# A change to a kernel

A Trainium2 kernel in Tile. Each change is traced through the code before it is run; then its result is given, and at the end why.

## The inputs

From the reference program:

~~~python
D_MODEL = 1024
BATCH = 1
SEQ = 256
DEPTH = 1
CHUNK = 64
N_META = 16
D_MIX = D_MODEL
A_WIDTH = D_MIX // 2
A_HEAD_DIM = 64
A_HEADS = A_WIDTH // (2 * A_HEAD_DIM)
B_WIDTH = D_MIX - A_WIDTH
B_KEY_DIM = 128
B_VAL_DIM = 128
B_HEADS = B_WIDTH // B_VAL_DIM
ROPE_THETA = 10000.0
Q_BLOCK = 128
A_QK = A_HEADS * 2 * A_HEAD_DIM
A_V = A_HEADS * 2 * A_HEAD_DIM
B_QF = B_HEADS * B_KEY_DIM
B_IG = B_HEADS * B_VAL_DIM
IN_SPLITS = (A_QK, A_QK, A_V, B_QF, B_QF, B_IG, B_IG)
D_IN = A_QK * 2 + A_V + B_QF * 2 + B_IG * 2
N_EXPERTS = 32
TOP_K = 4
D_EXPERT = D_MODEL
SWIGLU_ALPHA = 1.702
SWIGLU_LIMIT = 7.0
EXPERT_BLOCK = 256
DEEPNORM_ALPHA = (2 * DEPTH) ** 0.25
DEEPNORM_BETA = (8 * DEPTH) ** -0.25
LN_EPS = 1e-5
RMS_EPS = 1e-5
kernel_name = 'hybrid_diffattn_hgrn2_moe_block'
_drawn_inputs = setup_inputs
def setup_inputs(seed: int = 0) -> dict:
    key = jax.random.key(seed)
    ks = jax.random.split(key, 24)
    f32 = jnp.float32
    nrm = lambda k, s: jax.random.normal(k, s, f32)
    return {
        'x': nrm(ks[0], (BATCH, SEQ, D_MODEL)),
        'meta_tokens': nrm(ks[1], (N_META, D_MODEL)),
        'ln_emb_g': 1.0 + 0.02 * nrm(ks[2], (D_MODEL,)),
        'ln_emb_b': 0.02 * nrm(ks[3], (D_MODEL,)),
        'w_in': nrm(ks[4], (DEPTH, D_MODEL, D_IN)) * D_MODEL ** -0.5,
        'lambda_q1': 0.1 * nrm(ks[5], (DEPTH, A_HEAD_DIM)),
        'lambda_k1': 0.1 * nrm(ks[6], (DEPTH, A_HEAD_DIM)),
        'lambda_q2': 0.1 * nrm(ks[7], (DEPTH, A_HEAD_DIM)),
        'lambda_k2': 0.1 * nrm(ks[8], (DEPTH, A_HEAD_DIM)),
        'subln_g': 1.0 + 0.02 * nrm(ks[9], (DEPTH, 2 * A_HEAD_DIM)),
        'hgrn_lb_table': 0.5 * nrm(ks[10], (DEPTH + 1, B_QF)),
        'hgrn_norm_g': 1.0 + 0.02 * nrm(ks[11], (DEPTH, B_VAL_DIM)),
        'w_out': nrm(ks[12], (DEPTH, D_MIX, D_MODEL)) * (D_MIX ** -0.5) * DEEPNORM_BETA,
        'ln1_g': 1.0 + 0.02 * nrm(ks[13], (DEPTH, D_MODEL)),
        'ln1_b': 0.02 * nrm(ks[14], (DEPTH, D_MODEL)),
        'w_router': nrm(ks[15], (DEPTH, D_MODEL, N_EXPERTS)) * D_MODEL ** -0.5,
        'b_router': 0.01 * nrm(ks[16], (DEPTH, N_EXPERTS)),
        'w_gate_up': nrm(ks[17], (DEPTH, N_EXPERTS, D_MODEL, 2 * D_EXPERT)) * D_MODEL ** -0.5,
        'b_gate_up': 0.01 * nrm(ks[18], (DEPTH, N_EXPERTS, 2 * D_EXPERT)),
        'w_down': nrm(ks[19], (DEPTH, N_EXPERTS, D_EXPERT, D_MODEL)) * (D_EXPERT ** -0.5) * DEEPNORM_BETA,
        'b_down': 0.01 * nrm(ks[20], (DEPTH, N_EXPERTS, D_MODEL)),
        'ln2_g': 1.0 + 0.02 * nrm(ks[21], (DEPTH, D_MODEL)),
        'ln2_b': 0.02 * nrm(ks[22], (DEPTH, D_MODEL)),
    }
def setup_inputs(seed=0):
    import zlib
    import numpy as np
    out = dict(_drawn_inputs(seed))
    spreads = {}
    factors = {'lambda_q1': 8.0,
     'subln_g': 3.368,
     'hgrn_lb_table': 2.848,
     'hgrn_norm_g': 4.573,
     'b_router': 3.047,
     'b_gate_up': 8.0,
     'b_down': 8.0,
     'ln2_g': 2.745,
     'ln2_b': 2.828}
    for name, (base, spread) in spreads.items():
        noise = np.random.default_rng([zlib.crc32(name.encode()), seed]).standard_normal(out[name].shape)
        drawn = base * np.exp(spread * noise) if base else spread * noise
        out[name] = jnp.asarray(drawn.astype(out[name].dtype))
    for name, factor in factors.items():
        out[name] = (out[name] * factor).astype(out[name].dtype)
    return out
~~~

## The kernel

This version passes the check below. Parts that the changes do not touch are left out, as marked.

~~~python
import math
from contextlib import ExitStack
import numpy as np
import concourse.bacc as bacc
import concourse.bass as bass
import concourse.tile as tile
from concourse import mybir
from concourse.bass_utils import run_bass_kernel_spmd
F32 = mybir.dt.float32
F32R = mybir.dt.float32r
I32 = mybir.dt.int32
U32 = mybir.dt.uint32
AF = mybir.ActivationFunctionType
OP = mybir.AluOpType
PSUM = mybir.MemoryType.PSUM if hasattr(mybir, "MemoryType") else bass.MemoryType.PSUM
P = 128
D = 1024
T = 256
NM = 16
L = T + NM
NE = 32
SL = 64
KT = D // P
ALPHA = 2.0 ** 0.25
LAM0 = 0.8 - 0.6 * math.exp(0.0)
EPS = 1e-5
RING, RAW, SPL, T1, T4 = 6, 4, 3, 9, 4
PIECES = ([j for m in range(4) for j in (16 + m, 12 + m)] + [20, 21, 22, 23, 24, 25, 26, 27]
          + [j for m in range(4) for j in (m, 4 + m)] + [8, 9, 10, 11])
HEADS = [4, 5, 6, 7, 0, 1, 2, 3]
C_ID, C_TRI, C_ONE, C_IOTA, C_IOTA1 = 0, 128, 256, 384, 416
C_KC = C_IOTA1 + P
C_KR, C_GRP, C_SEL = C_KC + 2, C_KC + 2 + NE, C_KC + 4 + NE
C_CAP = C_SEL + 2 * 2
NC_CONST = C_CAP + NE
E_ROT, E_COS = 0, 128
E_SIN, E_MSK = E_COS + L, E_COS + 2 * L
NC_MIX = E_MSK + 5 * 64
V_EG, V_EB, V_SUB, V_HN, V_LB, V_LAM, V_G1, V_B1 = 0, 8, 16, 17, 18, 26, 30, 38
NC_VEC, NC_VEC0 = 46, 16
STEPS = """
both 0, pad 0
split 3, prefetch 1, split 4
project 2, fold 0, split 5
project 3
project 4, fold 1, split 6, split 7
project 5
project 6, split 8, split 9
project 7
project 8, diagonal, split 10
project 9, lam, split 11, values_b 0, split 12, level 0
project 10, prefetch 1, level 1, values_b 2
project 11, split 13, level 2
project 12, level 3, values_b 3
project 13, split 14, level 4, split 15
project 14, level 5, values_b 1, split 16
project 15, level 6
project 16, level 7, split 17, split 18
project 17, meta, residual, split 19
project 18, rope_k 0, split 20, out_b 1
project 19, split 21, rope_q 0, out_b 0, rope_q 1, out_b 2, split 22
project 20, split 23, norm 5, norm 4, rope_k 1, out_b 3, pad 1
project 21, rope_q 2, norm 6, scores 0 0
project 22, norm 7, rope_k 2, prefetch 1
project 23, scores 0 1, split 24, split 25, scores 1 0
project 24, turn 0 0, rope_k 3, scores 1 1, turn 0 1, split 26, split 27
project 25, turn 1 0, scores 2 0, rope_q 3
project 26, turn 1 1, begin 0, scores 2 1, values_a 0, split 28
project 27, values_a 2, out_a 0, scores 3 0, begin 1, turn 2 0, values_a 1, mix 0 0, split 29, out_a 1, scores 3 1
turn 3 0, split 30, turn 2 1, mix 0 1, norm 0, values_a 3, out_a 2, mix 0 2, norm 1, turn 3 1, mix 1 0, split 31
mix 1 1, prefetch 3, norm 2, mix 1 2, out_a 3, mix 1 3, split 32, mix 0 3, norm 3, split 33, split 34, mix 1 4
mix 0 4, split 35, close, prefetch 1, mix 0 5, mix 1 5, mix 0 6, mix 0 7, mix 1 6
"""
NS = 2
UNITS = [(64, (0, 1)), (32, (28, 29, 30, 31)), (128, (2,)), (64, (18, 19)), (64, (16, 17)), (64, (14, 15)), (64, (12, 13)),
         (64, (5,)), (64, (10, 11)), (128, (3,)), (64, (8, 9)), (32, (24, 25, 26, 27)), (128, (4,)),
         (32, (20, 21, 22, 23)), (64, (6, 7))]
def constants():
    c = np.zeros((P, NC_CONST), np.float32)
    i = np.arange(P)
    c[:, C_ID:C_ID + P] = np.eye(P)
    c[:, C_TRI:C_TRI + P] = i[:, None] < i[None, :]
    c[:, C_ONE:C_ONE + P] = 1.0
    c[:, C_IOTA:C_IOTA + NE] = np.arange(NE)
    c[:, C_IOTA1:C_IOTA1 + P] = np.arange(1, P + 1)
    e = np.arange(NE)
    key = np.where(e < NS, 1e6 - e, NE - 1 - e)
    c[:, C_KC] = key[i % NE]
    c[:, C_KC + 1] = 6 * (i % NE)
    c[:, C_KR:C_KR + NE] = key
    for j in range(2):
        c[:, C_GRP + j] = i // NE % 2 == j
        for r in range(NS):
            c[:, C_SEL + j * NS + r] = (i // NE % 2 == j) & (i % NE == r)
    for w, unit in UNITS:
        c[:, C_CAP + np.array(unit)] = w
    x = np.zeros((P, NC_MIX), np.float32)
    rot = np.zeros((P, P), np.float32)
    for m in range(2):
        for j in range(32):
            rot[m * 64 + j, m * 64 + 32 + j] = -1.0
            rot[m * 64 + 32 + j, m * 64 + j] = 1.0
    x[:, E_ROT:E_ROT + P] = rot.T
    pos = np.arange(L, dtype=np.float32)
    inv = (1.0 / (np.float32(10000.0) ** (np.arange(0, 64, 2, dtype=np.float32) / np.float32(64)))).astype(np.float32)
    ang = (pos[:, None] * inv[None, :]).astype(np.float32)
    ang = np.concatenate([ang, ang, ang, ang], axis=1).T
    x[:, E_COS:E_COS + L] = np.cos(ang)
    x[:, E_SIN:E_SIN + L] = np.sin(ang)
    for lv, m in enumerate((1, 2, 4, 8, 16)):
        tt = np.arange(P).reshape(-1, 2, m)[:, 1].reshape(-1)
        x[:, E_MSK + lv * 64:E_MSK + lv * 64 + 64] = (
            (i[:, None] // (2 * m) == tt[None, :] // (2 * m)) & ((i[:, None] // m) % 2 == 0))
    return c, x
def build(ctx, tc, x, meta, consts_d, mixc_d, vecs_d, rows_d, win_d, wout_d, wr_d, br_d, bgu_d, bdn_d, wexp_d, out):
    nc = tc.nc
    cpool = ctx.enter_context(tc.tile_pool(name="cpool", bufs=1))
    small = ctx.enter_context(tc.tile_pool(name="small", bufs=2))
    ps = ctx.enter_context(tc.tile_pool(name="ps", bufs=2, space=bass.MemoryType.PSUM))
# ... lines 120 to 122 left out
    wpool = wst.enter_context(tc.tile_pool(name="wpool", bufs=1, side="right"))
    rawst = ExitStack()
    pool = rawst.enter_context(tc.tile_pool(name="pro", bufs=1, side="right"))
    ring = ctx.enter_context(tc.tile_pool(name="ring", bufs=RING))
    def slot(name):
        return ring.tile([P, 4096], F32, name=name, tag="w")
    c4, c1, c2, c3 = (slot("c%d" % i) for i in range(4))
    def bank(tag):
        return ps.tile([P, 512], F32, name="ps_" + tag, tag=tag, bufs=4 if tag == "s" else 2)
    def t1(name, shape=(P, L), dt=F32):
        return cpool.tile(list(shape), dt, name=name, tag="t1", bufs=T1)
    def t4(name, shape=(P, D), dt=F32):
        return cpool.tile(list(shape), dt, name=name, tag="t4", bufs=T4)
    h = cpool.tile([P, 2, D], F32, name="h")
    con = cpool.tile([P, NC_CONST], F32, name="con")
    vec = cpool.tile([P, NC_VEC], F32, name="vec")
    mixc = pool.tile([P, NC_MIX], F32, name="mixc")
# ... lines 140 to 142 left out
    def fetch(i):
        t = pool.tile([P, 1024], F32, name="wraw", tag="raw", bufs=RAW)
        nc.sync.dma_start(t, win_d[i] if i < 28 else wout_d[i - 28])
        wraw[i] = t
    parts = {}
    def split(i):
        raw = wraw.pop(i)
        hi = wpool.tile([P, 1024], F32R, name="whi", tag="hi", bufs=SPL)
        lo = wpool.tile([P, 1024], F32R, name="wlo", tag="lo", bufs=SPL)
        nc.scalar.copy(hi, raw)
        nc.vector.tensor_tensor(lo, raw, hi.bitcast(F32), op=OP.subtract)
        parts[i] = (hi, lo)
        if i + RAW < 36:
            fetch(i + RAW)
    epst = cpool.tile([P, 1], F32, name="epst")
    nc.vector.memset(epst, EPS)
    warm = small.tile([P, 1], F32, name="warm", bufs=1)
    nc.scalar.activation(warm, epst, AF.Sqrt)
    nc.sync.dma_start(hm, meta)
    for a in range(2):
        for c in range(2):
            nc.sync.dma_start(h[:, a, c * 512:(c + 1) * 512], xv[:, a, c * 512:(c + 1) * 512])
    nc.scalar.dma_start(con[:, 0:P], consts_d[:, 0:P])
    nc.scalar.dma_start(vec[:, 0:NC_VEC0], vecs_d[:, 0:NC_VEC0])
    ident = con[:, C_ID:C_ID + P]
    ones = con[:, C_ONE:C_ONE + P]
    for i in range(RAW):
        fetch(i)
    wr = cpool.tile([P, KT, NE], F32, name="wr")
    br = cpool.tile([1, NE], F32, name="br")
    brb = cpool.tile([P, NE], F32, name="brb")
    bgu = cpool.tile([P, 2, 512], F32R, name="bgu")
# ... lines 175 to 177 left out
    def row_bcast(r, name):
        t = pool.tile([P, D], F32, name=name, tag="raw", bufs=RAW)
        nc.sync.dma_start(t, bass.AP(tensor=rows_d.tensor, offset=rows_d.offset + r * D, ap=[[0, P], [1, D]]))
        return t
    def ln_stats(src, n, nm):
        st = small.tile([P, 2, 6], F32, name="st_" + nm, tag="st", bufs=3)
        for c in range(2):
            nc.vector.bn_stats(st[:n, c, :], src[:, c * 512:(c + 1) * 512])
        mv = small.tile([P, 2], F32, name="mv_" + nm, tag="mv", bufs=3)
        nc.vector.bn_aggr(mv[:n], st[:n])
        sd = small.tile([P, 1], F32, name="sd_" + nm, tag="sd", bufs=3)
        nc.scalar.activation(sd[:n], mv[:n, 1:2], AF.Sqrt, bias=epst[:n], scale=1.0)
        rs = small.tile([P, 1], F32, name="rs_" + nm, tag="rs", bufs=3)
        nc.vector.reciprocal(rs[:n], sd[:n])
        return mv[:n, 0:1], rs[:n]
    hH = c1[:, 0:KT * L].bitcast(F32R).rearrange("p (k t) -> p k t", k=KT)
    hL7 = pool.tile([P, L], F32R, name="hL7")
# ... lines 195 to 198 left out
    def keep_busy(dst, n):
        for _ in range(n):
            nc.tensor.matmul(dst, ident, ident, start=True, stop=True)
    keep_busy(tb[7][:, 384:512], 9)
    for src, n, c0, more in ((hm[:, :], NM, 0, 2), (h[:, 0, :], P, NM, 5), (h[:, 1, :], P, NM + P, 4)):
        mu, rs = ln_stats(src, n, "e")
        if c0 > NM:
            nmr = small.tile([P, 1], F32, name="nmr")
# ... lines 207 to 220 left out
    lb = cpool.tile([P, 4], F32, name="lb")
    olb = cpool.tile([P, 4], F32, name="olb")
    nlam = cpool.tile([P, 1], F32, name="nlam")
    sub8 = cpool.tile([P, 1], F32, name="sub8")
    def bounds():
        nc.sync.dma_start(vec[:, NC_VEC0:], vecs_d[:, NC_VEC0:])
        lbd = small.tile([P, 4], F32, name="lbd", bufs=1)
        nc.vector.tensor_tensor(lbd, vec[:, V_LB:V_LB + 4], vec[:, V_LB + 4:V_LB + 8], op=OP.subtract)
        nc.scalar.activation(lb, lbd, AF.Sigmoid)
        nc.vector.tensor_scalar(olb, lb, -1.0, 1.0, op0=OP.mult, op1=OP.add)
        nc.vector.tensor_scalar(sub8, vec[:, V_SUB:V_SUB + 1], 1.0 - LAM0, None, op0=OP.mult)
    def lam():
        lp = small.tile([64, 2], F32, name="lp", bufs=1)
        nc.vector.tensor_tensor(lp, vec[0:64, V_LAM:V_LAM + 2], vec[0:64, V_LAM + 2:V_LAM + 4], op=OP.mult)
        b = bank("g")
        nc.tensor.matmul(b[:, 0:2], ones[0:64, :], lp, start=True, stop=True)
        le = small.tile([P, 2], F32, name="le", bufs=1)
        nc.scalar.activation(le, b[:, 0:2], AF.Exp)
        nc.vector.scalar_tensor_tensor(nlam, le[:, 1:2], -LAM0, le[:, 0:1], op0=OP.add, op1=OP.subtract)
    def router_fold(half):
        b = bank("g")
        if half == 0:
# ... lines 243 to 260 left out
    def residual():
        eg, eb = row_bcast(0, "eg"), row_bcast(1, "eb")
        for a in range(2):
            nc.vector.tensor_tensor(h[:, a, :], h[:, a, :], eg, op=OP.mult)
            nc.vector.tensor_tensor(h[:, a, :], h[:, a, :], eb, op=OP.add)
    rc, rings = [0], []
    def chunk(src, parts=1):
# ... lines 268 to 270 left out
        if i == RING + 1:
            t = cpool.tile([P, 4096], F32, name="wchunk", tag="yacc")
        elif j < RING:
            t = ring.tile([P, 4096], F32, name="wchunk", tag="w")
        else:
            t = rings[0 if j == RING else 1].tile([P, 4096], F32, name="wchunk", tag="w")
# ... lines 277 to 279 left out
        return t
    def project(i, n, post):
        whi, wlo = parts.pop(i)
        b = bank("pj")
        for k in range(KT):
            ks = slice(k * P, (k + 1) * P)
            for j, (w, v) in enumerate(((whi, hH[:, k]), (whi, hL[k]), (wlo, hH[:, k]))):
                nc.tensor.matmul(b[:, 0:n], w[:, ks], v[:, L - n:L], start=(k == 0 and j == 0),
                                 stop=(k == KT - 1 and j == 2))
        post(b[:, 0:n])
    def both(i):
        bs = []
        for q in range(2):
            bs.append((bank("g" if q else "pj"), parts.pop(i + q)) + posts[i + q])
        for k in range(KT):
            ks = slice(k * P, (k + 1) * P)
            for b, (whi, wlo), n, _ in bs:
                for j, (w, v) in enumerate(((whi, hH[:, k]), (whi, hL[k]), (wlo, hH[:, k]))):
                    nc.tensor.matmul(b[:, 0:n], w[:, ks], v[:, L - n:L], start=(k == 0 and j == 0),
                                     stop=(k == KT - 1 and j == 2))
        for b, _, n, post in bs:
            post(b[:, 0:n])
    def part(c, o, n, rows=P):
        return c[0:rows, o:o + n]
# ... lines 304 to 306 left out
    Tns = [part(c3, 3584, 512), pool.tile([P, 256], F32, name="Tn1")]
    Tmns = [pool.tile([P, 32], F32, name="Tmn%d" % i) for i in range(2)]
    Tm = pool.tile([P, 4, NM], F32, name="Tm")
    Km = pool.tile([P, 4, NM], F32, name="Km")
# ... lines 311 to 313 left out
    vmt = pool.tile([P, 512], F32, name="vm")
# ... lines 315 to 323 left out
    turn = {}
    def pad(i):
        if i == 0:
            nc.gpsimd.memset(part(c4, 1024, 1024), 0.0)
            nc.gpsimd.memset(vmt, 0.0)
        else:
            nc.gpsimd.memset(part(c3, 3424, 512), 0.0)
    def take(bufs, key):
        turn[key] = turn.get(key, -1) + 1
        return bufs[turn[key] % len(bufs)]
    yHL = cpool.tile([P, 2, 8, T], F32R, name="yHL", tag="yacc")
    yH, yL = yHL[:, 0], yHL[:, 1]
    def post_f(m):
        def post(b):
            s, s2 = t1("sgf"), t1("sgn")
            nc.scalar.activation(s, b, AF.Sigmoid)
            nc.scalar.activation(s2, b, AF.Sigmoid, scale=-1.0)
            lo, hi = olb[:, m:m + 1], lb[:, m:m + 1]
            nc.vector.tensor_scalar(Tm[:, m, :], s[:, 0:NM], lo, hi, op0=OP.mult, op1=OP.add)
            nc.vector.tensor_scalar(Tx[:, m, :], s[:, NM:L], lo, hi, op0=OP.mult, op1=OP.add)
            nc.vector.tensor_scalar(Km[:, m, :], s2[:, 0:NM], lo, None, op0=OP.mult)
            nc.vector.tensor_scalar(Kx[:, m, :], s2[:, NM:L], lo, None, op0=OP.mult)
        return post
    def post_q(m):
        def post(b):
            s = t1("sgq")
            nc.scalar.activation(s[:, 0:T], b, AF.Sigmoid)
            nc.vector.scalar_tensor_tensor(Qx[:, m, :], b, float(P) ** -0.5, s[:, 0:T], op0=OP.mult, op1=OP.mult)
        return post
    def post_g(m):
        def post(b):
            s = t1("sgg")
            nc.scalar.activation(s[:, 0:T], b, AF.Sigmoid)
            nc.vector.tensor_tensor(sg[:, m, :], b, s[:, 0:T], op=OP.mult)
        return post
    st = {}
    def hg_diag():
        for c in range(2):
            b = bank("s")
            for j in range(4):
                i = c * 4 + j
                nc.tensor.matmul(b[:, j * P:(j + 1) * P], Kx[:, i // 2, (i % 2) * P:(i % 2 + 1) * P],
                                 Qx[:, i // 2, (i % 2) * P:(i % 2 + 1) * P], start=True, stop=True)
            nc.vector.tensor_tensor(ATd.rearrange("p h a t -> p (h a) t")[:, c * 4:(c + 1) * 4, :],
                                    b.rearrange("p (i t) -> p i t", t=P),
                                    ident[:, None, :].to_broadcast([P, 4, P]), op=OP.mult)
        nc.vector.tensor_tensor(Qf, Qf, Tf, op=OP.mult)
        st["T"], st["Tm"] = Tf, Tm.rearrange("p h t -> p (h t)")
    def hg_level(lv):
# ... lines 373 to 379 left out
        if m <= 64:
            for i in range(8):
                n0 = i * (64 // m)
                nc.tensor.matmul(b[:, i * 64:(i + 1) * 64], Kf[:, i * P:(i + 1) * P],
                                 Qv[:, n0:n0 + 64 // m, 1, :], start=True, stop=True)
        else:
            for hh in range(4):
                nc.tensor.matmul(b[:, hh * P:(hh + 1) * P], Kx[:, hh, 0:P], Qx[:, hh, P:T], start=True, stop=True)
        Tv = st["T"].rearrange("p (n u) -> p n u", u=2)
        nc.vector.tensor_tensor(Qv[:, :, 1, :], Qv[:, :, 1, :], Tv[:, :, 0:1].to_broadcast([P, nb, m]), op=OP.mult)
        if m <= 64:
            nc.vector.tensor_tensor(Kv[:, :, 0, :], Kv[:, :, 0, :], Tv[:, :, 1:2].to_broadcast([P, nb, m]), op=OP.mult)
            Tn = Tns[lv % 2][:, 0:nb]
            nc.vector.tensor_tensor(Tn, Tv[:, :, 0], Tv[:, :, 1], op=OP.mult)
            st["T"] = Tn
        bv = b.rearrange("p (i t) -> p i t", t=64)
        if m <= 16:
            msk = mixc[:, E_MSK + lv * 64:E_MSK + (lv + 1) * 64].bitcast(I32)
            dst = ATv.rearrange("p i (n u m) -> p i n u m", u=2, m=m)[:, :, :, 1, :]
            nc.vector.copy_predicated(
                dst, msk.rearrange("p (n m) -> p n m", m=m)[:, None, :, :].to_broadcast([P, 8, 64 // m, m]),
                bv.rearrange("p i (n m) -> p i n m", m=m))
        elif m <= 64:
# ... lines 403 to 407 left out
        if m <= 8:
            nbm = 64 // (2 * m)
            Kmv = Kmf.rearrange("p (n u m) -> p n u m", u=2, m=m)
            Tmv = st["Tm"].rearrange("p (n u) -> p n u", u=2)
            nc.gpsimd.tensor_tensor(Kmv[:, :, 0, :], Kmv[:, :, 0, :], Tmv[:, :, 1:2].to_broadcast([P, nbm, m]), op=OP.mult)
            Tn = Tmns[lv % 2][:, 0:nbm]
            nc.gpsimd.tensor_tensor(Tn, Tmv[:, :, 0], Tmv[:, :, 1], op=OP.mult)
            st["Tm"] = Tn
    def hg_meta():
        for c in range(2):
            b = bank("s")
            for j in range(2):
                nc.tensor.matmul(b[0:NM, j * T:(j + 1) * T], Km[:, 2 * c + j, :], Qx[:, 2 * c + j, :],
                                 start=True, stop=True)
            nc.scalar.copy(ATm[0:NM, 2 * c:2 * c + 2, :].rearrange("p h t -> p (h t)"), b[0:NM])
    def post_v(nm, m):
        def post(b):
            s = take(vts, "vt")
            nc.scalar.copy(s, b)
            vals[nm, m] = s
        return post
    def v_turn(nm, m):
        vx, vm = vals[nm]
        s = vals.pop((nm, m))
        c = bank("g")
        nc.tensor.transpose(c[0:NM, 0:P], s[:, 0:NM], ident)
        for a in range(2):
            nc.tensor.transpose(c[:, P + a * P:2 * P + a * P], s[:, NM + a * P:NM + (a + 1) * P], ident)
        nc.vector.tensor_copy(vm[0:NM, m * P:(m + 1) * P], c[0:NM, 0:P])
        nc.vector.tensor_copy(vx[:, :, m * P:(m + 1) * P], c[:, P:3 * P].rearrange("p (a t) -> p a t", a=2))
    rp = {}
    def post_r(key, n):
        def post(b):
            s = take(rss, "rs")
            nc.scalar.copy(s[:, 0:n], b)
            rp[key] = s
        return post
    def rope(key, dst, m, n):
        s = rp.pop(key)
        c = bank("g")
        nc.tensor.matmul(c[:, 0:n], mixc[:, E_ROT:E_ROT + P], s[:, 0:n], start=True, stop=True)
        t = t1("rt")
        nc.vector.tensor_tensor(t[:, 0:n], c[:, 0:n], mixc[:, E_SIN + L - n:E_SIN + L], op=OP.mult)
        nc.vector.tensor_tensor(s[:, 0:n], s[:, 0:n], mixc[:, E_COS + L - n:E_COS + L], op=OP.mult)
        nc.vector.tensor_tensor(dst[:, m, :], s[:, 0:n], t[:, 0:n], op=OP.add)
    os = {}
    def square(row, o):
        ss = small.tile([P, 2], F32, name="ss", bufs=3)
        for a in range(2):
            sq = t1("sq")
            nc.scalar.activation(sq[:, 0:P], o[:, a, :], AF.Square, accum_out=ss[:, a:a + 1])
        os[row] = (o, ss)
    def fin(row):
        o, ss = os.pop(row)
        nc.scalar.activation(ss, ss, AF.Sqrt, bias=epst, scale=1.0 / P)
        nc.vector.reciprocal(ss, ss)
        yt = t1("yt")[:, 0:T].rearrange("p (a v) -> p a v", a=2)
        nc.vector.tensor_tensor(yt, o, ss[:, :, None].to_broadcast([P, 2, P]), op=OP.mult)
        c = bank("g")[:, 0:T]
        for a in range(2):
# ... lines 468 to 478 left out
    def scores(hh, a):
        nk = NM + P * (a + 1)
        sc = [bank("s")[:, 0:nk] for m in range(2)]
        for m in range(2):
            nc.tensor.matmul(sc[m], qT[m * 64:(m + 1) * 64, hh, a * P:(a + 1) * P],
                             kT[m * 64:(m + 1) * 64, hh, 0:nk], start=True, stop=True)
        mx = small.tile([P, 2], F32, name="mx", bufs=3)
        for m in range(2):
            nc.vector.memset(sc[m][0:64, nk - 64:nk], -1e30)
            nc.vector.tensor_reduce(mx[:, m:m + 1], sc[m], axis=mybir.AxisListType.X, op=OP.max)
        nc.vector.tensor_scalar(mx, mx, -0.125, None, op0=OP.mult)
        p = take(prs, "pr")
        z = small.tile([P, 2], F32, name="z", bufs=3)
# ... lines 492 to 495 left out
        nc.vector.tensor_tensor(z[:, 1:2], z[:, 1:2], nlam, op=OP.mult)
        nc.vector.tensor_scalar(p[:, 1, 0:nk], p[:, 1, 0:nk], z[:, 1:2], None, op0=OP.mult)
        nc.vector.scalar_tensor_tensor(p[:, 0, 0:nk], p[:, 0, 0:nk], z[:, 0:1], p[:, 1, 0:nk],
                                       op0=OP.mult, op1=OP.add)
        aT[hh, a] = p
    def a_turn(hh, a):
        p = aT.pop((hh, a))
        if a == 0:
            aT[hh] = (take(aTms, "aTm"), take(aT0s, "aT0"))
        aTm, aT0 = aT[hh]
        c = bank("g")
        nc.tensor.transpose(c[0:NM, 0:P], p[:, 0, 0:NM], ident)
        for s in range(a + 1):
            nc.tensor.transpose(c[:, (s + 1) * P:(s + 2) * P], p[:, 0, NM + s * P:NM + (s + 1) * P], ident)
        nc.scalar.copy(aTm[0:NM, a * P:(a + 1) * P], c[0:NM, 0:P])
        nc.scalar.copy(aT0[:, a * P:(2 * a + 1) * P], c[:, P:(a + 2) * P])
    def token_major(row, terms):
        o = bank("s")[:, 0:T].rearrange("p (a v) -> p a v", a=2)
        for a in range(2):
            for j, (w, v) in enumerate(terms[a]):
                nc.tensor.matmul(o[:, a, :], w, v, start=(j == 0), stop=(j == len(terms[a]) - 1))
        square(row, o)
    def out_a(hh):
        aTm, aT0 = aT.pop(hh)
        va, vam = vals["a"]
        hs = slice(hh * P, (hh + 1) * P)
        token_major(hh, [[(aTm[:, 0:P], vam[:, hs]), (aT0[:, 0:P], va[:, 0, hs])],
                         [(aTm[:, P:T], vam[:, hs]), (aT0[:, P:T], va[:, 0, hs]), (aT0[:, T:T + P], va[:, 1, hs])]])
    def out_b(hh):
        vb, vbm = vals["b"]
        hs = slice(hh * P, (hh + 1) * P)
        token_major(4 + hh, [[(ATm[:, hh, 0:P], vbm[:, hs]), (ATd[:, hh, 0, :], vb[:, 0, hs])],
                             [(ATm[:, hh, P:T], vbm[:, hs]), (ATx[:, hh, :], vb[:, 0, hs]),
                              (ATd[:, hh, 1, :], vb[:, 1, hs])]])
# ... lines 530 to 536 left out
    posts += [(L, post_v("a", m)) for m in range(4)]
    pre, mix = [], []
    def prefetch(n):
        for _ in range(n):
            pre.append(chunk(wexp_d[len(pre)]))
    def begin(a):
        mix.append([bank("s" if a else "pj") for _ in range(2)])
    def mixin(a, n):
        k = HEADS[n]
        whi, wlo = parts[28 + n]
        for c in range(2):
            cs = slice(c * 512, (c + 1) * 512)
            for j in range(3):
                y = (yL if j == 1 else yH)[:, k]
                nc.tensor.matmul(mix[a][c], y[:, a * P:(a + 1) * P], (wlo if j == 2 else whi)[:, cs],
                                 start=(n == 0 and j == 0), stop=(n == KT - 1 and j == 2))
    def close():
        rawst.close()
        rings.append(ctx.enter_context(tc.tile_pool(name="ring2", bufs=1)))
    do = dict(both=both, project=lambda i: project(i, *posts[i]), split=split, prefetch=prefetch, fold=router_fold, residual=residual,
              diagonal=hg_diag, lam=lam, level=hg_level, meta=hg_meta, out_a=out_a, out_b=out_b, norm=fin, scores=scores,
              turn=a_turn, values_a=lambda m: v_turn("a", m), values_b=lambda m: v_turn("b", m), begin=begin, mix=mixin, pad=pad,
              rope_q=lambda m: rope(("q", m), qT, m, T), rope_k=lambda m: rope(("k", m), kT, m, L), close=close)
    bounds()
    split(2)
    for step in STEPS.strip().replace("\n", ",").split(","):
        name, *args = step.split()
        do[name](*map(int, args))
    wst.close()
    rings.append(ctx.enter_context(tc.tile_pool(name="ring3", bufs=2, side="right")))
    prefetch(3)
    msk = cpool.tile([P, 2, NE], F32, name="msk")
    gat = cpool.tile([P, 2, NE], F32, name="gat")
    psm = cpool.tile([P, 2, NE], F32, name="psm")
    hTs, mus = {}, {}
    def total1(a):
        ha = h[:, a, :]
        for c in range(2):
            cs = slice(c * 512, (c + 1) * 512)
            nc.vector.scalar_tensor_tensor(ha[:, cs], ha[:, cs], ALPHA, mix[a][c], op0=OP.mult, op1=OP.add)
        mus[a] = ln_stats(ha, P, "l1")
    def turn1(a):
        hTs[a] = t4("h1T", (P, KT, P))
        for c in range(2):
            b = bank("s")
            for k in range(4):
                nc.tensor.transpose(b[:, k * P:(k + 1) * P], h[:, a, (c * 4 + k) * P:(c * 4 + k + 1) * P], ident)
            (nc.vector.tensor_copy if a and c else nc.scalar.copy)(hTs[a][:, c * 4:c * 4 + 4, :],
                                                                   b.rearrange("p (k t) -> p k t", t=P))
    lg = bank("g").rearrange("p (a q e) -> p a q e", a=2, q=8)
    def logits(a, ks):
        for k in ks:
            nc.tensor.matmul(lg[:, a, 0:4, :], hTs[a][:, k, :], wr[:, k, None, :].to_broadcast([P, 4, NE]),
                             start=(k == 0), stop=(k == KT - 1))
    ls = small.tile([P, 2, NE], F32, name="lgs", bufs=1)
    m8 = small.tile([P, 2, 8], F32, name="m8", bufs=1)
    def choose(a):
        nc.vector.scalar_tensor_tensor(ls[:, a, :], lg[:, a, 0, :], mus[a][1], brb, op0=OP.mult, op1=OP.add)
        i8 = small.tile([P, 8], U32, name="i8")
        nc.vector.max(m8[:, a, :], ls[:, a, :])
        nc.vector.max_index(i8, m8[:, a, :], ls[:, a, :])
        f8 = small.tile([P, 8], F32, name="f8")
        nc.vector.tensor_copy(f8, i8)
        eq = small.tile([P, 4, NE], F32, name="eq", bufs=1)
        nc.vector.tensor_tensor(eq, con[:, None, C_IOTA:C_IOTA + NE].to_broadcast([P, 4, NE]),
                                f8[:, 0:4][:, :, None].to_broadcast([P, 4, NE]), op=OP.is_equal)
        nc.vector.tensor_reduce(msk[:, a, :], eq.rearrange("p j e -> p e j"), axis=mybir.AxisListType.X, op=OP.add)
    cn = bank("g")[:, 0:2 * NE].rearrange("p (a e) -> p a e", a=2)
    def position(a):
        nc.tensor.matmul(cn[:, a, :], con[:, C_TRI:C_TRI + P], msk[:, a, :], start=True, stop=(a == 0))
        if a:
            nc.tensor.matmul(cn[:, a, :], ones, msk[:, 0, :], start=False, stop=True)
        nc.vector.scalar_tensor_tensor(psm[:, a, :], cn[:, a, :], 1.0, msk[:, a, :], op0=OP.add, op1=OP.mult)
    def normal(a):
        mu, rs = mus[a]
        nmr = small.tile([P, 1], F32, name="nmr")
        nc.vector.scalar_tensor_tensor(nmr, mu, -1.0, rs, op0=OP.mult, op1=OP.mult)
        nc.scalar.activation(h[:, a, :], h[:, a, :], AF.Identity, bias=nmr, scale=rs)
    def weigh(a):
        nm = small.tile([P, 1], F32, name="nm")
        nc.vector.tensor_scalar(nm, m8[:, a, 0:1], -1.0, None, op0=OP.mult)
        ex = small.tile([P, NE], F32, name="ex")
        nc.scalar.activation(ex, ls[:, a, :], AF.Exp, bias=nm, scale=1.0)
        e4 = small.tile([P, 4], F32, name="e4")
        zz = small.tile([P, 1], F32, name="zz")
        nc.scalar.activation(e4, m8[:, a, 0:4], AF.Exp, bias=nm, scale=1.0, accum_out=zz)
        nc.vector.reciprocal(zz, zz)
        nc.vector.scalar_tensor_tensor(gat[:, a, :], ex, zz, msk[:, a, :], op0=OP.mult, op1=OP.mult)
    def hot(pc, n, w):
        G = t1("G", (P, 2, n, w))
        nc.vector.tensor_tensor(G, con[:, None, None, C_IOTA1:C_IOTA1 + w].to_broadcast([P, 2, n, w]),
                                pc[:, :, :, None].to_broadcast([P, 2, n, w]), op=OP.is_equal)
        return G
    def hot1(G, pc, n, a):
        w = P // n
        nc.vector.tensor_tensor(G[:, a], con[:, None, C_IOTA1:C_IOTA1 + w].to_broadcast([P, n, w]),
                                pc[:, a, :][:, :, None].to_broadcast([P, n, w]), op=OP.is_equal)
    def gather(G, amid=None):
        XT = t4("XT", (P, KT, P))
# ... lines 636 to 644 left out
        for k in range(KT):
            src, gk, bk = bs[k // 4][:, k % 4 * P:k % 4 * P + ns], vec[:, V_G1 + k:V_G1 + k + 1], vec[:, V_B1 + k:V_B1 + k + 1]
            if k >= 4:
                nc.vector.tensor_scalar(XT[:, k, 0:ns], src, gk, bk, op0=OP.mult, op1=OP.add)
            else:
                nc.scalar.activation(XT[:, k, 0:ns], src, AF.Identity, bias=bk, scale=gk)
        return XT
    def gated(G, gc):
        Gg = t1("Gg", G.shape)
        nc.vector.tensor_tensor(Gg, G, gc[:, :, :, None].to_broadcast(G.shape), op=OP.mult)
        return Gg
    def turned(Gg):
        cb = bank("g")
        ns = Gg.shape[2] * Gg.shape[3]
        for a in range(2):
            nc.tensor.transpose(cb[0:ns, a * P:(a + 1) * P], Gg[:, a].rearrange("p n w -> p (n w)"), ident)
        C = t1("C", (P, 2, P))
        nc.vector.tensor_copy(C[0:ns], cb[0:ns, 0:T].rearrange("p (a t) -> p a t", a=2))
        return C[0:ns]
    def swiglu(gu):
        g = t1("g", (P, 256))
        up = t1("up", (P, 256))
        sgm = t1("sgm", (P, 256))
        nc.vector.tensor_scalar(g, gu[:, 0:256], 7.0, None, op0=OP.min)
        nc.scalar.activation(sgm, g, AF.Sigmoid, scale=1.702)
        nc.vector.tensor_scalar(up, gu[:, 256:512], 7.0, -7.0, op0=OP.min, op1=OP.max)
        nc.vector.scalar_tensor_tensor(up, up, 1.0, g, op0=OP.add, op1=OP.mult)
        nc.vector.tensor_tensor(up, up, sgm, op=OP.mult)
        return up
    def act_turn(up):
        tr = bank("g")
        for c in range(2):
            nc.tensor.transpose(tr[:, c * P:(c + 1) * P], up[:, c * P:(c + 1) * P], ident)
        at = t1("at", (P, 2, P))
        nc.vector.tensor_copy(at, tr[:, 0:256].rearrange("p (c s) -> p c s", c=2))
        return at
    def bias_of(src, w):
        t = t1("sel", (P, 256), F32R)
        k = 6 if w == 32 else 2
        src = src[:, 2:4] if k == 2 and src.shape[1] == 6 else src
        nc.gpsimd.tensor_copy(t[:, 0:k * w].rearrange("p (j w) -> p j w", j=k), src.to_broadcast([P, k, w]))
        return t[:, 0:k * w]
    def expert64(X, Y, u, w, sel, amid=()):
        def then(p):
            for q, f in amid:
                if p == q:
                    f()
        def gate_up(pp, half=None):
            gu = bank("pj")
            nc.tensor.matmul(gu, sel, bgu[:, pp], start=True, stop=False)
# ... lines 695 to 729 left out
    def expert128(X, Y, w, sel, amid=()):
        def then(p):
            for q, f in amid:
                if p == q:
                    f()
        def gate_up(pp):
            gus = [bank("s" if pp else "pj") for _ in range(2)]
            for ab in range(2):
                nc.tensor.matmul(gus[ab], sel[:, ab * P:(ab + 1) * P], bgu[:, pp], start=True, stop=False)
            for kh in range(2):
                wv = w(pp * 2 + kh).rearrange("p (k c) -> p k c", k=4)
                for ab in range(2):
                    for k in range(4):
                        nc.tensor.matmul(gus[ab], X[:, kh * 4 + k, :], wv[:, k, ab * 512:(ab + 1) * 512],
                                         start=False, stop=(kh == 1 and k == 3))
                then(pp * 2 + kh)
            return [swiglu(g) for g in gus]
        def down(c):
            wv = w(4 + c).rearrange("p (f c) -> p f c", f=KT)
            for f in range(KT):
                nc.tensor.matmul(dn[c], aT[f // 2][:, f % 2, :], wv[:, f, :], start=(f == 0), stop=(f == KT - 1))
            (nc.vector.tensor_copy if c else nc.scalar.copy)(Y[:, c * 512:(c + 1) * 512], dn[c])
# ... lines 752 to 760 left out
    def expert32(X, Y, u, w, sel, amid=()):
        def then(p):
            for q, f in amid:
                if p == q:
                    f()
# ... lines 766 to 780 left out
        at = act_turn(up)
# ... lines 782 to 791 left out
    def spread(q):
        row = late["both"][:, 2 + q, :]
        for c in range(2):
            b = bank("s")
            nc.tensor.matmul(b, ones[0:1, :], row[0:1, c * 512:(c + 1) * 512], start=True, stop=True)
            nc.scalar.copy(row[:, c * 512:(c + 1) * 512], b)
    def combine(C, Y):
        acc = late["both"]
        for a in range(2):
            for c in range(2):
                cs = slice(c * 512, (c + 1) * 512)
                o = bank("s")
                nc.tensor.matmul(o, C[:, a, :], Y[0:C.shape[0], cs], start=True, stop=True)
                nc.vector.tensor_tensor(acc[:, a, cs], acc[:, a, cs], o, op=OP.add)
    def dynamic(e6, parts=1):
        return lambda i: chunk(wexp_d[bass.ds(e6 + i, 1)].rearrange("a p c -> p (a c)"), parts if i > 2 else 1)
    def weights(r, parts=1):
        if r < NS:
            return lambda i: pre[r * 6 + i] if r * 6 + i < len(pre) else chunk(wexp_d[r * 6 + i])
        return dynamic(nc.sync.value_load(ordi[0:1, r:r + 1], min_val=0, max_val=(NE - 1) * 6), parts)
    perm = small.tile([P, NE], F32, name="perm", bufs=1)
    cc = small.tile([P, 1], F32, name="cc", bufs=1)
    ordi = cpool.tile([1, 65], I32, name="ordi")
    sels = cpool.tile([P, 6, NE], F32, name="sels")
    psms = cpool.tile([P, 2, NE], F32, name="psms")
    gats = cpool.tile([P, 2, NE], F32, name="gats")
    def ranks():
# ... lines 819 to 825 left out
        kc = small.tile([P, 1], F32, name="kc", bufs=1)
        nc.vector.scalar_tensor_tensor(kc, cc, float(NE), con[:, C_KC:C_KC + 1], op0=OP.mult, op1=OP.add)
        kr = small.tile([P, NE], F32, name="kr", bufs=1)
        nc.vector.scalar_tensor_tensor(kr, b[:, NE:2 * NE], float(NE), con[:, C_KR:C_KR + NE], op0=OP.mult, op1=OP.add)
        rk = small.tile([P, 1], F32, name="rk", bufs=1)
        nc.vector.tensor_scalar(kr, kr, kc, 0.0, op0=OP.is_gt, op1=OP.add, accum_out=rk)
        nc.vector.tensor_scalar(perm, con[:, C_IOTA:C_IOTA + NE], rk, None, op0=OP.is_equal)
    def places():
        b = bank("g")
        nc.tensor.matmul(b[0:1, 0:NE], con[0:NE, C_KC + 1:C_KC + 2], perm[0:NE, :], start=True, stop=True)
        nc.tensor.matmul(b[0:1, NE:2 * NE], cc[0:NE, :], perm[0:NE, :], start=True, stop=True)
        ordf = small.tile([1, 65], F32, name="ordf", bufs=1)
        nc.vector.tensor_copy(ordf[:, 0:NE], b[0:1, 0:NE])
        nc.vector.tensor_tensor(ordf[:, NE:2 * NE], b[0:1, NE:2 * NE], con[0:1, C_CAP:C_CAP + NE], op=OP.is_gt)
        nc.vector.tensor_reduce(ordf[:, 64:65], ordf[:, NE:2 * NE], axis=mybir.AxisListType.X, op=OP.max)
        nc.vector.tensor_copy(ordi, ordf)
    late = {}
    def gates_turn():
        late["bdn"] = bdn = t4("bdn", (NE + 1, D))
        nc.scalar.dma_start(bdn[0:NE], bdn_d)
        nc.scalar.dma_start(bdn[NE:NE + 1], rows_d[3:4])
        late["gT"] = gT = t1("gT", (NE + 1, T))
        nc.vector.memset(gT[NE:NE + 1], ALPHA)
        for a in range(2):
            gt = bank("g")
            nc.tensor.transpose(gt[0:NE, 0:P], gat[:, a, :], ident)
            nc.scalar.copy(gT[0:NE, a * P:(a + 1) * P], gt[0:NE, 0:P])
    def places_turn():
        late["pT"] = pT = t1("pT", (NE, 2, P))
        for a in range(2):
            b = bank("g")
            nc.tensor.transpose(b[0:NE, 0:P], psm[:, a, :], ident)
            nc.scalar.copy(pT[:, a, :], b[0:NE, 0:P])
    def sort():
        pT, gT = late.pop("pT"), late["gT"]
        for q in range(6):
            nc.vector.tensor_scalar(sels[:, q, :], perm, con[:, C_GRP + q - 2:C_GRP + q - 1] if 2 <= q < 4 else 0.0, None,
                                    op0=OP.mult)
        for a in range(2):
            b = bank("g")
            nc.tensor.matmul(b[:, 0:NE], pT[:, a, :], perm[0:NE, :], start=True, stop=True)
            nc.tensor.matmul(b[:, NE:2 * NE], gT[0:NE, a * P:(a + 1) * P], perm[0:NE, :], start=True, stop=True)
            nc.vector.tensor_copy(psms[:, a, :], b[:, 0:NE])
            nc.vector.tensor_copy(gats[:, a, :], b[:, NE:2 * NE])
    def load_rows():
        late["both"] = acc = cpool.tile([P, 4, D], F32, name="acc", tag="yacc")
        for q in range(2):
            nc.scalar.dma_start(acc[0:1, 2 + q, :], rows_d[4 + q:5 + q, :])
        nc.scalar.dma_start(acc[0:1, 0, :], rows_d[2:3, :])
# ... lines 875 to 899 left out
    G = t1("G", (P, 2, 2, SL))
# ... lines 901 to 904 left out
    XT = gather(G, lambda: (position(1), hot1(G, psm[:, :, 0:2], 2, 1)))
    total, Cs, Ys, Gs = {}, {}, {}, {}
    coming = {0: XT}
    def span(i):
        return slice(UNITS[i][1][0], UNITS[i][1][-1] + 1)
    def one_hots(i):
        Gs[i] = hot(psms[:, :, span(i)], len(UNITS[i][1]), UNITS[i][0])
        coming[i] = gather(Gs[i])
    def slot_gates(i):
        Cs[i] = turned(gated(Gs[i], gats[:, :, span(i)]))
    def weigh_first():
        for a in range(2):
            weigh(a)
        Gs[0] = gated(G, gat[:, :, 0:2])
    def turn_first():
        gates_turn()
        Cs[0] = turned(Gs[0])
    def begin_total():
        for a in range(2):
            total[a] = [bank("s") for _ in range(2)]
            for c in range(2):
                nc.tensor.matmul(total[a][c], ident, late["both"][:, a, c * 512:(c + 1) * 512], start=True, stop=False)
    def add_total(i, c):
        for a in range(2):
            nc.tensor.matmul(total[a][c], Cs[i][:, a, :], Ys[i][:, c * 512:(c + 1) * 512], start=False, stop=(i == end))
    chosen = {}
    def choose_bias(i, r):
        src = con[:, C_SEL:C_SEL + 2 * NS].rearrange("p (j r) -> p j r", j=2) if r < NS else sels
        chosen[r] = bias_of(src[:, :, r:r + 1], UNITS[i][0])
    line = [(i, r) for i, (_, unit) in enumerate(UNITS) for r in unit]
    choose_bias(*line.pop(0))
    end = len(UNITS) - 1
    for i, (w, unit) in enumerate(UNITS):
        XT = coming.pop(i)
# ... lines 939 to 972 left out
    def finish(src):
        g2, b2 = acc[:, 2, :], acc[:, 3, :]
        st = small.tile([P, 2, 2, 6], F32, name="st_l2", bufs=1)
        mv = small.tile([P, 2, 2], F32, name="mv_l2", bufs=1)
        rs = small.tile([P, 2], F32, name="rs_l2", bufs=1)
        nmr = small.tile([P, 2], F32, name="nmr_l2", bufs=1)
# ... lines 979 to 990 left out
        for a in range(2):
            f0, f1 = res[a][:, 0:512], res[a][:, 512:1024]
            nc.vector.scalar_tensor_tensor(f1, src(a, 1), mv[:, a, 0:1], g2[:, 512:1024], op0=OP.subtract, op1=OP.mult)
            nc.vector.scalar_tensor_tensor(f1, f1, rs[:, a:a + 1], b2[:, 512:1024], op0=OP.mult, op1=OP.add)
            eng = nc.vector if a else nc.gpsimd
            eng.tensor_tensor(f0, f0, g2[:, 0:512], op=OP.mult)
            eng.tensor_tensor(f0, f0, b2[:, 0:512], op=OP.add)
            for c, f in ((0, f0), (1, f1)):
                (nc.scalar if c else nc.sync).dma_start(ov[:, a, c * 512:(c + 1) * 512], f)
# ... lines 1000 to 1005 left out
    with tc.If(anyv > 0):
        with tc.For_i(0, NE, 1) as r:
            ovr = nc.values_load(ordi[0:1, bass.ds(r + NE, 1)], min_val=0, max_val=1)
            with tc.If(ovr > 0):
                pc = small.tile([P, 2, 1], F32, name="pc", bufs=1)
                gc = small.tile([P, 2, 1], F32, name="gc", bufs=1)
                sc = small.tile([P, 6, 1], F32, name="sc", bufs=1)
                nc.vector.tensor_copy(pc, psms[:, :, bass.ds(r, 1)])
                nc.vector.tensor_tensor(gc, pc, con[:, None, bass.ds(r + C_CAP, 1)].to_broadcast([P, 2, 1]), op=OP.is_gt)
                nc.vector.tensor_tensor(gc, gc, gats[:, :, bass.ds(r, 1)], op=OP.mult)
                nc.vector.tensor_copy(sc, sels[:, :, bass.ds(r, 1)])
                e6 = nc.sync.value_load(ordi[0:1, bass.ds(r, 1)], min_val=0, max_val=(NE - 1) * 6)
                for base in (0, P):
                    if base:
                        nc.vector.tensor_scalar(pc, pc, float(-base), None, op0=OP.add)
                    G = hot(pc, 1, P)
                    XT = gather(G)
                    C = turned(gated(G, gc))
                    Y = t4("Y")
# ... lines 1025 to 1027 left out
def layouts(i):
    f = lambda a: np.ascontiguousarray(np.asarray(a))
    x = f(i["x"]).reshape(T, D)
    vec = np.zeros((P, NC_VEC), np.float32)
    vec[:, V_EG:V_EG + 8] = f(i["ln_emb_g"]).reshape(8, P).T
    vec[:, V_EB:V_EB + 8] = f(i["ln_emb_b"]).reshape(8, P).T
    vec[:, V_SUB] = f(i["subln_g"])[0]
    vec[:, V_HN] = f(i["hgrn_norm_g"])[0]
    vec[:, V_LB:V_LB + 8] = f(i["hgrn_lb_table"]).reshape(8, P).T
    vec[:, V_G1:V_G1 + 8] = f(i["ln1_g"])[0].reshape(8, P).T
    vec[:, V_B1:V_B1 + 8] = f(i["ln1_b"])[0].reshape(8, P).T
    vec[0:64, V_LAM:V_LAM + 4] = np.stack([f(i[k])[0] for k in ("lambda_q1", "lambda_q2", "lambda_k1", "lambda_k2")], 1)
    rows = np.stack([f(i["ln_emb_g"]), f(i["ln_emb_b"]), f(i["ln1_g"])[0], f(i["ln1_b"])[0], f(i["ln2_g"])[0],
                     f(i["ln2_b"])[0]])
    win = f(i["w_in"])[0].reshape(8, P, 28, P).transpose(2, 1, 0, 3).reshape(28, P, 1024)[PIECES]
    wout = f(i["w_out"])[0].reshape(8, P, 1024)[HEADS]
    wr = f(i["w_router"])[0].reshape(8, P, NE).transpose(1, 0, 2)
    br = f(i["b_router"])[0].reshape(1, NE)
    bgu = np.tile(f(i["b_gate_up"])[0].reshape(NE, 2, 2, 256, 2).transpose(2, 0, 1, 4, 3).reshape(64, 2, 512), (2, 1, 1))
    bdn = f(i["b_down"])[0]
    wexp = np.empty((NE, 6, P, 4096), np.float32)
    wexp[:, 0:4] = (f(i["w_gate_up"])[0].reshape(NE, 2, 4, P, 2, 2, 256, 2)
                    .transpose(0, 4, 1, 3, 2, 5, 7, 6).reshape(NE, 4, P, 4096))
    wexp[:, 4:6] = f(i["w_down"])[0].reshape(NE, 8, P, 2, 512).transpose(0, 3, 2, 1, 4).reshape(NE, 2, P, 4096)
    cc, xc = constants()
    return dict(x=x, meta=f(i["meta_tokens"]), consts=cc, mixc=xc, vecs=vec, rows=rows, win=win, wout=wout, wr=wr,
                br=br, bgu=bgu, bdn=bdn, wexp=wexp.reshape(NE * 6, P, 4096))
def kernel(**inputs):
    nc = bacc.Bacc("TRN2", target_bir_lowering=False, num_devices=1)
    arrays, args = {}, []
    for name, a in layouts(inputs).items():
        a = np.ascontiguousarray(a)
        arrays["in_" + name] = a
        args.append(nc.dram_tensor("in_" + name, a.shape, mybir.dt.from_np(a.dtype), kind="ExternalInput").ap())
    out = nc.dram_tensor("out_0", (T, D), F32, kind="ExternalOutput").ap()
    with tile.TileContext(nc) as tc, ExitStack() as ctx:
        build(ctx, tc, *args, out)
    r = run_bass_kernel_spmd(nc, [arrays], core_ids=[0])
    return r.results[0]["out_0"].reshape(1, T, D)
~~~

## The check

Each version is built for the chip and then run in the instruction-level simulator with its race detector on. The run must end, and the outputs must be finite and agree with the reference within bounds. A version can fail by a data race, a semaphore race, a deadlock, NaN or inf, wrong values, a read of memory that it has not written, or a refusal by the build. The simulator fills memory that was never written with NaN and refuses most reads of bytes that still belong to an earlier tile. Tile gives a tile its slot at its first write; tiles of one tag take their slots in the order in which the code first writes them, while other ready work may be reordered; a deadlock over slots is found when the kernel is built. The race detector takes semaphore waits and drains, with what follows from them, as order. Queue order serves between TensorE's matmuls and transposes, except in the row-tile case below; on another engine it does not order a compute instruction's write after an earlier compute instruction's read, whatever the distance. It also counts as data races, when nothing orders them, two engines on one PSUM bank and 32-partition quadrant, reads included; two matmuls from different row tiles of one tiling mode into one bank and quadrant; and two Pool instructions in which different Q7 cores both read or both write the same 16 partitions, the cores being counted from each operand's start partition. A wait on an engine's compute instruction covers its earlier compute instructions. Most reads of SBUF or PSUM bytes last written under another tensor's name are refused, padding included.

## Change 1, to the kernel above

~~~diff
--- before.py
+++ after.py
@@ -59,16 +59,16 @@
 project 17, meta, residual, split 19
 project 18, rope_k 0, split 20, out_b 1
 project 19, split 21, rope_q 0, out_b 0, rope_q 1, out_b 2, split 22
-project 20, split 23, norm 5, norm 4, rope_k 1, out_b 3, pad 1
-project 21, rope_q 2, norm 6, scores 0 0
-project 22, norm 7, rope_k 2, prefetch 1
-project 23, scores 0 1, split 24, split 25, scores 1 0
+project 20, split 23, rope_k 1, out_b 3, pad 1, norm 5, norm 4
+project 21, rope_q 2, scores 0 0
+project 22, norm 6, rope_k 2
+project 23, norm 7, prefetch 1, scores 0 1, split 24, split 25, scores 1 0
 project 24, turn 0 0, rope_k 3, scores 1 1, turn 0 1, split 26, split 27
 project 25, turn 1 0, scores 2 0, rope_q 3
 project 26, turn 1 1, begin 0, scores 2 1, values_a 0, split 28
-project 27, values_a 2, out_a 0, scores 3 0, begin 1, turn 2 0, values_a 1, mix 0 0, split 29, out_a 1, scores 3 1
-turn 3 0, split 30, turn 2 1, mix 0 1, norm 0, values_a 3, out_a 2, mix 0 2, norm 1, turn 3 1, mix 1 0, split 31
-mix 1 1, prefetch 3, norm 2, mix 1 2, out_a 3, mix 1 3, split 32, mix 0 3, norm 3, split 33, split 34, mix 1 4
+project 27, values_a 1, values_a 2, out_a 0, scores 3 0, turn 2 0, mix 0 0, split 29, scores 3 1, out_a 1, turn 2 1
+mix 0 1, split 30, turn 3 0, values_a 3, out_a 2, norm 0, mix 0 2, turn 3 1, norm 1, begin 1, mix 1 0, split 31
+mix 1 1, out_a 3, prefetch 3, mix 1 2, norm 2, mix 1 3, split 32, mix 0 3, norm 3, split 33, split 34, mix 1 4
 mix 0 4, split 35, close, prefetch 1, mix 0 5, mix 1 5, mix 0 6, mix 0 7, mix 1 6
 """
 NS = 2
~~~

### Trace

1. The diff touches only the `STEPS` string.
   - Line "project 20": `norm 5, norm 4` move from ahead of `rope_k 1, out_b 3, pad 1` to behind them. Tags: `ss` (3 slots), `t1` (9), PSUM `s` (4) and `g` (2).
   - Lines "project 21" to "project 23": `norm 6` moves from after `rope_q 2` to after `project 22`; `norm 7` and `prefetch 1` move from around `project 22` to after `project 23`. Tags: `ss`, `t1`, `s`, `g`, ring `w`.
   - Line "project 27" and the two after it: `values_a 1` comes earlier; `out_a 1` comes after `scores 3 1`; `turn 2 1` comes before `split 30` and `turn 3 0`; `begin 1` moves to just before `mix 1 0`; `prefetch 3` follows `out_a 3`. Tags: `s`, `pj`, `g`, `ss`, `t1`, `w`.

2. First hunk, PSUM. `token_major` makes `o = bank("s")[:, 0:T]` and calls `square(row, o)`, which keeps `os[row] = (o, ss)`. The bank is held until `fin(row)` reads `o` in `nc.vector.tensor_tensor(yt, o, ss...)`.
   - The calls run `out_b 1`, `out_b 0`, `out_b 2`, `out_b 3`, for rows 5, 4, 6, 7.
   - Before the change at most three rows were open, because `norm 5, norm 4` came before `out_b 3`. After it, four are open.
   - `s` has `bufs=4`. Four open banks just fit, and no other `s` tile is asked for between `out_b 3` and `norm 5`: `pad 1` is a memset. PSUM alone does not block.

3. First hunk, the statistics tile. `ss = small.tile([P, 2], F32, name="ss", bufs=3)` has three slots. Its first write is `nc.scalar.activation(sq[:, 0:P], o[:, a, :], AF.Square, accum_out=ss[:, a:a + 1])`, and its last readers are in `fin`. By hand, in the new order:
   - `out_b 1`: row 5, first `ss`, slot 1 of 3.
   - `out_b 0`: row 4, second `ss`, slot 2 of 3.
   - `out_b 2`: row 6, third `ss`, slot 3 of 3.
   - `out_b 3`: row 7, fourth `ss`. No `fin` has come yet in the code, so no slot is free.
   - `norm 5`: `fin(5)`, which would release row 5's `ss`.
   
   In the old order `norm 5` and `norm 4` came before `out_b 3`, so the fourth tile found two slots released. The live count there was at most three.

4. Can the scheduler escape by letting `fin(5)` run ahead of the blocked square of row 7? Ready work may be reordered, so this has to be followed instruction by instruction.
   - `fin(5)` starts with `nc.scalar.activation(ss, ss, AF.Sqrt, ...)` and `nc.vector.reciprocal(ss, ss)`. Both work in place on row 5's `ss`, need no new slot, and can be taken early.
   - The next line is `yt = t1("yt")...` followed by `nc.vector.tensor_tensor(yt, o, ss[...]...)`. That instruction reads `ss`, so row 5's `ss` cannot be released before it. It is also the first write of `yt`, a tile of tag `t1`.
   - `square` for row 7 takes `sq = t1("sq")`, the same tag, and its first write is the very `activation` that also first-writes the fourth `ss`. In code order that write precedes `yt` of row 5.
   - Tiles of one tag are first written in code order. So `yt` of row 5 must follow `sq` of row 7, whatever number of the nine `t1` slots is free.
   
   The cycle is therefore: `sq`/`ss` of row 7 waits for a slot of `ss`; that slot needs the release of an open row; the release needs that row's `yt` multiply; that multiply must follow `sq` of row 7 in tag `t1`.

5. Does another open row break the cycle? Rows 4 and 6 hold the other two `ss` slots. `norm 4` comes just after `norm 5`, and `norm 6` two lines later; each writes its own `yt` after the same `sq`. All three holders stand behind the same blocked write. `ss` is touched nowhere else in the printed code. The left-out tail of `fin` can only add later accesses, and the printed multiply already suffices.

6. Second hunk. `norm 6` and `norm 7` now fall after `project 22` and `project 23`. Counting `s` while ignoring step 4: after `norm 5, norm 4`, rows 6 and 7 hold two banks. `scores 0 0` takes two more, `bank("s")[:, 0:nk] for m in range(2)`, making four. `norm 6` and `norm 7` precede `scores 0 1`, so its two banks are available. `prefetch 1` comes later than before; the body of `chunk` is partly left out, but the DMA is only asked for later.

7. Third hunk, `pj` and `s`. `begin` only calls `bank`, and a slot is given at the first write, in `mixin`.
   - `mix[0]`'s two `pj` banks are first written at `mix 0 0`, after `project 27`'s bank, in both versions.
   - `out_a 0`, `out_a 1` and `out_a 2` hold three `s` banks and three `ss` tiles before `norm 0`. That is the limit of `ss` but not over it.
   - `scores 3 0` runs with one bank held, and `scores 3 1` also with one, since `out_a 1` now follows it: three in use.
   - `norm 0` and `norm 1` come before `mix 1 0`. Row 2 then holds one bank and `mix[1]` two, and `out_a 3` makes four. `norm 2` and `norm 3` release two before `turn1` asks for more.

8. Third hunk, producers. `out_a 1` needs `values_a 1` and both turns of head 1. `values_a 1` now stands right after `project 27`, and its `vals.pop((nm, m))` entry comes from an earlier project, the `"a"` posts being the last appended. `turn 1 0` and `turn 1 1` stand on the two lines before. `turn 2 0` and `turn 2 1` come after `scores 2 0` and `scores 2 1`, so `aT.pop((hh, a))` finds its keys. `out_a 3` follows `turn 3 1` and `values_a 3`. The lengths of the lists `prs`, `aTms` and `vts` are left out. So no count is claimed for them.

9. Weighing. The late hunks show no fault in the printed lines. In the first hunk, `out_b 3` asks for a fourth `ss` with three slots taken, and every release lies behind a `t1` first write that must follow the blocked instruction. This does not depend on schedule or timing, and a deadlock over slots is found when the kernel is built, before any value is computed. The forecast is a slot deadlock, reported while the kernel is being built.

Verdict before the run: it deadlocks (chance of passing: 4 in 100).

### Result

The version deadlocked.

~~~text
DeadlockException: Deadlock detected!
Tile wchunk_1394 (needed by I-1395, InstDMACopy from kernel.py::279) is waiting for a slot of tag 'w' of pool 'ring' (bufs=6); all of that tag's slots are held by c0_75, c1_76, c2_77, c3_78, wchunk_331, wchunk_712.
Tile whi_1413 (needed by I-1415, InstTensorCopy from kernel.py::152) is waiting for a slot of tag 'hi' of pool 'wpool' (bufs=3); all of that tag's slots are held by whi_1147, whi_1187, whi_1219.
Tile ss_1237 (needed by I-1239, InstActivation from kernel.py::458) is waiting for a slot of tag 'ss' (without tag= or offset=, a tile's tag is its name) of pool 'small' (bufs=3); all of that tag's slots are held by ss_1116, ss_1165, ss_1182.
Tile wraw_1417 (needed by I-1418, InstDMACopy from kernel.py::145) is waiting for a slot of tag 'raw' of pool 'pro' (bufs=4); all of that tag's slots are held by wraw_1108, wraw_1151, wraw_1191, wraw_1223.
If the tiles on a line above must be live at the same time, raise bufs= for their tag or give some of them another tag.
  line 1063, in kernel: with tile.TileContext(nc) as tc, ExitStack() as ctx:
~~~

## Trying a fix

Steps 3 to 5 found it. Line `ss_1237` says that `ss_1116`, `ss_1165` and `ss_1182` fill `bufs=3`: rows 5, 4 and 6, with row 7 asking. `norm 5` must precede `out_b 3`, behind `rope_k 1`; this spends no SBUF, unlike a fourth buffer.

~~~diff
--- before.py
+++ after.py
@@ -60,5 +60,5 @@
 project 18, rope_k 0, split 20, out_b 1
 project 19, split 21, rope_q 0, out_b 0, rope_q 1, out_b 2, split 22
-project 20, split 23, rope_k 1, out_b 3, pad 1, norm 5, norm 4
+project 20, split 23, rope_k 1, norm 5, out_b 3, pad 1, norm 4
 project 21, rope_q 2, scores 0 0
 project 22, norm 6, rope_k 2
~~~

Row 5's `yt` is now written ahead of row 7's `sq`, so its `ss` slot comes free. Rows 4, 6 and 7 then fill three slots, and `norm 4` asks for none. The late rows also peak at three `ss`, with four `s` banks at `out_a 3`. The remaining risk is the left-out buffer layout: `norm 4` follows `pad 1`, and `norm 6` follows `scores 0 0`. No space is added, so a pass is likely. Chance of passing: 87 in 100.

The patched version passed the check.

The pass confirms the cause: one release ahead of `out_b 3` removes the cycle, so the patch cures the fault for the check. It gives up only the move of `norm 5` behind `out_b 3, pad 1`. The later hunks ran only together, and nothing ran on a chip. The try's "`norm 5` must precede `out_b 3`" is too strong: `norm 4` there would also release a slot, and `bufs=4` for `ss`, space permitting, would give row 7 a slot without a release.

## Why change 1 failed

The rule that decides the case is the check's own: tiles of one tag are first written in code order. An open row can give up its `ss` only after its `yt` multiply, and that multiply may not overtake an earlier `sq` of the same tag `t1`. Before the change, `norm 5, norm 4` stood ahead of `out_b 3`, so the releases came first in the code and three buffers were enough.

On a chip. The build stops while the instructions are being ordered, so no program exists and nothing reaches a chip.

The trace in hindsight. Steps 3 and 4 decided it and hold: four rows against `bufs=3`, then the `t1` order that stops `fin` from running ahead. Step 2's "Four open banks just fit" also holds, and the message names no PSUM tag. Its lines on `w`, `hi` and `raw` are no separate faults: the patch changes none of those steps or their `bufs`, and with the `ss` cycle gone the build went through.

Step 5 does not need the left-out tail of `fin`, since the printed multiply suffices. Step 6 rests partly on the left-out body of `chunk`, and step 8 declines to count lists left out. The failing build stopped before it could test the later hunks. The patched version keeps them and passed, which agrees with steps 6 to 8 for that whole version.

To carry over. When a change reorders steps that open and close tiles, count the live tiles of each tag against its `bufs`, and check whether the releasing instruction first-writes a tile whose tag order puts it behind the blocked one.
